# A change to a kernel

A Trainium2 kernel in raw Bass. Each change is traced through the code before it is run; then its result is given, and at the end why.

## The inputs

From the reference program:

~~~python
D_MODEL = 2048
BATCH = 1
SEQ = 256
DEPTH = 1
CHUNK = 64
EPS = 1e-6
NEG_INF = -1e30
D_MIX = D_MODEL
DIFF_WIDTH = D_MIX // 2
GMLP_WIDTH = D_MIX - DIFF_WIDTH
DIFF_HEADS = 8
DIFF_QK_DIM = DIFF_WIDTH // DIFF_HEADS // 2
DIFF_V_DIM = 2 * DIFF_QK_DIM
ROPE_DIMS = DIFF_QK_DIM // 4
ROPE_THETA = 500000.0
Q_BLOCK = 128
GMLP_GROUPS = 8
GMLP_GROUP_CH = GMLP_WIDTH // GMLP_GROUPS
GMLP_LEN = 128
Q_COLS = DIFF_HEADS * 2 * DIFF_QK_DIM
K_COLS = DIFF_HEADS * 2 * DIFF_QK_DIM
V_COLS = DIFF_HEADS * DIFF_V_DIM
U_COLS = GMLP_WIDTH
Z_COLS = GMLP_WIDTH
IN_COLS = Q_COLS + K_COLS + V_COLS + U_COLS + Z_COLS
PEER_HEADS = 8
PEER_N_KEYS = 128
PEER_N_EXPERTS = PEER_N_KEYS * PEER_N_KEYS
PEER_QUERY_DIM = 256
PEER_HALF = PEER_QUERY_DIM // 2
PEER_TOPK = 16
PEER_TOKEN_BLOCK = 128
kernel_name = "hymba_diffattn_gmlp_peer_block"
_drawn_inputs = setup_inputs
def setup_inputs(seed: int = 0) -> dict:
    key = jax.random.key(seed)
    ks = jax.random.split(key, 20)
    f32 = jnp.float32
    nrm = lambda k, shape, s: jax.random.normal(k, shape, f32) * s
    gain = lambda k, shape: 1.0 + 0.02 * jax.random.normal(k, shape, f32)
    return {
        "x": jax.random.normal(ks[0], (BATCH, SEQ, D_MODEL), f32),
        "mix_norm_g": gain(ks[1], (DEPTH, D_MODEL)),
        "w_in": nrm(ks[2], (DEPTH, D_MODEL, IN_COLS), D_MODEL ** -0.5),
        "lambda_q1": nrm(ks[3], (DEPTH, DIFF_QK_DIM), 0.1),
        "lambda_k1": nrm(ks[4], (DEPTH, DIFF_QK_DIM), 0.1),
        "lambda_q2": nrm(ks[5], (DEPTH, DIFF_QK_DIM), 0.1),
        "lambda_k2": nrm(ks[6], (DEPTH, DIFF_QK_DIM), 0.1),
        "subln_g": gain(ks[7], (DEPTH, DIFF_V_DIM)),
        "gmlp_z_norm_g": gain(ks[8], (DEPTH, GMLP_WIDTH)),
        "gmlp_w_s": nrm(ks[9], (DEPTH, GMLP_GROUPS, GMLP_LEN, GMLP_LEN), GMLP_LEN ** -0.5),
        "gmlp_b_s": gain(ks[10], (DEPTH, GMLP_GROUPS, GMLP_LEN)),
        "gmlp_out_g": gain(ks[11], (DEPTH, GMLP_WIDTH)),
        "w_out": nrm(ks[12], (DEPTH, D_MIX, D_MODEL), D_MIX ** -0.5),
        "ffn_norm_g": gain(ks[13], (DEPTH, D_MODEL)),
        "peer_w_q": nrm(ks[14], (DEPTH, D_MODEL, PEER_HEADS * PEER_QUERY_DIM), D_MODEL ** -0.5),
        "peer_sub_keys": nrm(ks[15], (DEPTH, PEER_HEADS, 2, PEER_N_KEYS, PEER_HALF), PEER_HALF ** -0.5),
        "peer_u": nrm(ks[16], (DEPTH, PEER_N_EXPERTS, D_MODEL), D_MODEL ** -0.5),
        "peer_v": nrm(ks[17], (DEPTH, PEER_N_EXPERTS, D_MODEL), 0.3),
        "final_norm_g": gain(ks[18], (D_MODEL,)),
    }
def setup_inputs(seed=0):
    import zlib
    import numpy as np
    out = dict(_drawn_inputs(seed))
    spreads = {}
    factors = {'lambda_q1': 3.294,
     'lambda_q2': 64.0,
     'subln_g': 12.623,
     'gmlp_z_norm_g': 21.557,
     'gmlp_b_s': 18.962,
     'gmlp_out_g': 10.647,
     'ffn_norm_g': 11.407,
     'final_norm_g': 8.046}
    for name, (base, spread) in spreads.items():
        noise = np.random.default_rng([zlib.crc32(name.encode()), seed]).standard_normal(out[name].shape)
        drawn = base * np.exp(spread * noise) if base else spread * noise
        out[name] = __import__('jax').numpy.asarray(drawn.astype(out[name].dtype))
    for name, factor in factors.items():
        out[name] = (out[name] * factor).astype(out[name].dtype)
    return out
~~~

## The kernel

This version passes the check below. Parts that the changes do not touch are left out, as marked.

~~~python
import math
import numpy as np
import concourse.bass as bass
from concourse import mybir
from contextlib import ExitStack
FP32 = mybir.dt.float32
FP32R = mybir.dt.float32r
U32 = mybir.dt.uint32
ALU = mybir.AluOpType
ACT = mybir.ActivationFunctionType
AX = mybir.AxisListType
P = 128
T, D = 256, 2048
TT = T // P
KT = D // P
HALF = D // 2
BANK = 512
HEADS, QK, VD = 8, 64, 128
ROT = 8
CHUNK = 64
GROUPS = 8
EPS = 1e-6
LAMBDA_INIT = 0.8 - 0.6 * math.exp(-0.3 * 0)
PH, TOPK, NKEYS = 8, 16, 128
HC = 2 * PH
FLOOR = -3.0e38
NEG = -1e30
UNIT = 1024
N_PROJ, N_OUT, N_WQ, N_U, N_V = 5 * KT, 2 * KT, 2 * HC, 2 * NKEYS, 2 * NKEYS
OUT0 = N_PROJ
WQ0 = OUT0 + N_OUT
U0 = WQ0 + N_WQ
V0 = U0 + N_U
END = V0 + N_V
RAW_SLOTS, HI_SLOTS, LO_SLOTS = 4, 4, 2
VG = 8
N_VG = NKEYS // VG
Q_, K_, V_, Z_, U_ = range(5)
COLS = {Z_: 4096, U_: 3072, Q_: 0, K_: 1024, V_: 2048}
ATT0 = 3 * KT
COMBOS = TT * HEADS
BESIDE0, BESIDE1 = ATT0, ATT0 + 2 * KT
TOK8 = 8
PIECES = HC + 2 + PH + 2 * 7 + 1
PICKS_AT = (14, 24)
GATES_AT = (10, 20)
BANK0 = (0, 4, 0, 4, 4)
SPREAD_U = (2, 4, 6, 10)
E2A = 64
PAIRS = NKEYS // 2
SPREAD1 = 32
N_B = 28
B_ALL = T // TOK8
B2 = 4
def hybrid_peer_block(nc, x, w_in, w_out, wq_t, keys_t, u_t, peer_v, ws_t, bs_t, gain_t, z_gain, out_gain,
                      subln_gain, final_gain, lambdas, rope, out):
    ctx = ExitStack()
    with ctx:
        base = (nc.sbuf_base + 63) // 64 * 64
        def at(name, off, shape, dt=FP32):
            return nc.alloc_sbuf_tensor_at(name, shape, dt, offset=base + off)
        def sem(name):
            return ctx.enter_context(nc.semaphore(name))
        KB = 1024
        store = at("store", 0, [P, NKEYS, T])
        X = at("X", 0, [P, TT, D])
        GRP = at("GRP", 16 * KB, [P, 5, TT, HALF])
        MIX = at("MIX", 56 * KB, [P, TT, D])
        QT = at("QT", 72 * KB, [P, HEADS, T])
        KTr = at("KTr", 80 * KB, [P, HEADS, T])
        PR = at("PR", 88 * KB, [P, 2, 2, T])
        AM = at("AM", 92 * KB, [P, 2, T])
        AT = at("AT", 94 * KB, [P, 2, P])
        XS = at("XS", 72 * KB, [P, TT, D])
        SQ = at("SQ", 96 * KB, [P, HALF])
        JUNK = at("JUNK", 100 * KB, [P, HALF])
        RT = at("RT", 104 * KB, [P, 4, 2 * HEADS, ROT])
        SQX = at("SQX", 88 * KB, [P, TT, D])
        ZG = at("ZG", 110 * KB, [P, HALF])
        OG = at("OG", 114 * KB, [P, HALF])
        WST = at("WST", 118 * KB, [P, GROUPS, P])
        SG = at("SG", 122 * KB, [P, VD])
        LAMV = at("LAMV", 123 * KB, [P, 4, QK])
        ROPE = at("ROPE", 124 * KB, [P, 2, TT, ROT])
        SC = at("SC", 64 * KB, [P, TT, HC, NKEYS])
        QTQ = at("QTQ", 80 * KB, [P, HC, T])
        KEYS = at("KEYS", 96 * KB, [P, HC, NKEYS])
        CAND = at("CAND", 104 * KB, [P, PH, TOPK, TOPK])
        EQ = at("EQ", 112 * KB, [P, PH, TOPK, TOPK])
# ... lines 90 to 92 left out
        BEST = at("BEST", 126 * KB, [P, PH, TOPK])
        CI = at("CI", 126 * KB + 512, [P, PH, TOPK], U32)
        CIA = at("CIA", 127 * KB, [P, PH, TOPK], U32)
        CF = at("CF", 127 * KB + 512, [P, PH, TOPK])
        ROWS = at("ROWS", 62 * KB, [P, 3, PH * TOPK])
        xT = at("xT", 128 * KB, [P, KT, 2, T], FP32R)
        ACC = at("ACC", 128 * KB, [P, TT, D])
        WHL = at("WHL", 144 * KB, [P, VG, 2, T], FP32R)
        ONES = [(at("ONE1A", 122 * KB, [P, TOK8, NKEYS]), at("ONE2A", 126 * KB, [P, TOK8, E2A])),
                (at("ONE1B", 144 * KB, [P, 2, TOK8, NKEYS]), at("ONE2B", 152 * KB, [P, 2, TOK8, NKEYS])),
                (at("ONE1C", 0, [P, TOK8, NKEYS]), at("ONE2C", 4 * KB, [P, TOK8, E2A]))]
        FG = at("FG", 0, [P, D])
        FJ = at("FJ", 8 * KB, [P, HALF])
        RAW = at("RAW", 160 * KB, [P, RAW_SLOTS, UNIT])
        HI = at("HI", 176 * KB, [P, HI_SLOTS, UNIT], FP32R)
        LO = at("LO", 192 * KB, [P, LO_SLOTS, UNIT], FP32R)
        off = [200 * KB]
        def small(name, shape, dt=FP32):
            n = 4 * int(np.prod(shape[1:]))
            t = at(name, off[0], shape, dt)
            off[0] += (n + 31) // 32 * 32
            return t
        IDENT = small("IDENT", [P, P])
        IOTA = small("IOTA", [P, NKEYS])
        EG = small("EG", [P, 3, T])
        GT = small("GT", [P, 2, KT])
        BS = small("BS", [P, GROUPS])
        SS = small("SS", [P, 10])
        GS = small("GS", [P, 2, 3, TT, GROUPS])
        LAM = small("LAM", [P, 8])
        NB = small("NB", [P, 2, 2])
        LS = small("LS", [P, 2, 2])
        RL = small("RL", [P, 2, 2])
        GM = small("GM", [P, 3, PH])
        PS = ctx.enter_context(nc.psum_tensor("PS", [P, 8, BANK], FP32))
        x1_dram = nc.dram_tensor("x1_spill", [T, D], FP32).ap()
        raw_ready = [sem(f"raw_ready{i}") for i in range(RAW_SLOTS)]
        hi_ready, used = sem("hi_ready"), sem("used")
        lo_ready = [sem(f"lo_ready{i}") for i in range(LO_SLOTS)]
# ... lines 132 to 147 left out
        x1_ready, x1_saved, x1_back = sem("x1_ready"), sem("x1_saved"), sem("x1_back")
        tile_out = sem("tile_out")
# ... lines 150 to 152 left out
        picks, picks_tr, picks_out = sem("picks"), sem("picks_tr"), sem("picks_out")
        gelus = sem("gelus")
        one1, one2, one2g, g_done, g_read = sem("one1"), sem("one2"), sem("one2g"), sem("g_done"), sem("g_read")
        w_hi, w_lo, flushed = sem("w_hi"), sem("w_lo"), sem("flushed")
# ... lines 157 to 159 left out
        N_SMALL = 10
# ... lines 161 to 163 left out
            def former(slot, count):
                sp.wait_ge(lo_ready[slot % 2], count)
            def load(n, slot, src):
                if n is not None and n >= RAW_SLOTS:
                    former(slot, n // 2 - 1)
                sp.dma_start(RAW[:, slot, :], src).then_inc(raw_ready[slot], 16)
# ... lines 170 to 197 left out
        def _(pool):
# ... lines 199 to 217 left out
            for n in range(BESIDE0 + 1, BESIDE1, 2):
                pool.wait_ge(hi_ready, n + 1)
                pool.wait_ge(used, n - (LO_SLOTS - 1))
                nc.gpsimd.tensor_tensor(LO[:, n % 2, :], RAW[:, n % 4, :], HI[:, n % 4, :].bitcast(FP32),
                                        ALU.subtract).then_inc(lo_ready[n % 2], 1)
            pool.wait_ge(tr_lo, 24)
            pool.dma_start(KEYS[:], keys_t).then_inc(keys_ready, 16)
            pool.wait_ge(x1_ready, 8)
            for tt in range(TT):
                pool.dma_start(x1_dram[tt * P:(tt + 1) * P, :], X[:, tt, :]).then_inc(x1_saved, 16)
            pool.wait_ge(x1_saved, 16 * TT)
            def weigh(rows, tokens, batch):
                pool.wait_ge(one2, batch)
                width = rows.shape[-1]
                nc.gpsimd.tensor_tensor(rows, rows, EG[:, 2, tokens].unsqueeze(2).broadcast_to([P, TOK8, width]),
                                        ALU.mult).then_inc(one2g, 1)
            with pool.Fori(0, N_B) as b:
                weigh(ONES[0][1][:], bass.ds(b * TOK8, TOK8), b + 1)
            pool.wait_ge(used, V0)
            for tt in range(TT):
                pool.dma_start(ACC[:, tt, :], x1_dram[tt * P:(tt + 1) * P, :]).then_inc(x1_back, 16)
            for b in range(N_B, B_ALL):
                weigh(ONES[1][1][:, b % 2], slice(b * TOK8, (b + 1) * TOK8), b + 1)
            with pool.Fori(0, N_B) as b:
                weigh(ONES[2][1][:], bass.ds(b * TOK8, TOK8), b + (B_ALL + 1))
            pool.wait_ge(g_read, B_ALL + N_B)
            pool.wait_ge(used, V0 + 16 * 9)
            pool.dma_start(FG[:], final_gain.broadcast_to([P, D])).then_inc(fg_ready, 16)
        @block.scalar
        def _(act):
            def hi_part(slot):
                nc.scalar.activation(HI[:, slot, :], RAW[:, slot, :], ACT.Copy).then_inc(hi_ready, 1)
            def hi(n):
                act.wait_ge(raw_ready[n % 4], 16 * (n // RAW_SLOTS + 1))
                if n >= HI_SLOTS:
                    act.wait_ge(used, n - (HI_SLOTS - 1))
                hi_part(n % 4)
            def hi_at(it, per, u):
                act.wait_ge(raw_ready[u % 4], it * (4 * per) + 16 * (u // 4 + 1))
                act.wait_ge(used, it * per + (u - (HI_SLOTS - 1)))
                hi_part(u % 4)
            n_sums = [0]
            def squares(src, col, junk):
                if n_sums[0]:
                    act.wait_ge(sums, n_sums[0])
                n_sums[0] += 1
                nc.scalar.activation(junk, src, ACT.Square, accum_out=SS[:, col:col + 1]).then_inc(sums, 1)
            def root(count, dst):
                act.wait_ge(means, count)
                nc.scalar.activation(dst, dst, ACT.Sqrt).then_inc(roots, 1)
# ... lines 268 to 295 left out
            def heads_out(b):
                act.wait_ge(qk_tr, b + 1)
                nc.scalar.activation((QT, KTr)[b // 4][:, 2 * (b % 4):2 * (b % 4) + 2, :],
                                     PS[:, 4 + b % 4, :].rearrange("p (a b) -> p a b", a=2), ACT.Copy).then_inc(qk_out, 1)
# ... lines 300 to 316 left out
            def head_out(c):
                tt, h = divmod(c, HEADS)
                act.wait_ge(pv_done, c + 1)
                nc.scalar.activation(MIX[:, tt, h * VD:(h + 1) * VD], PS[:, 3, 0:VD], ACT.Copy).then_inc(pv_out, 1)
# ... lines 321 to 371 left out
            def gelu(pair, count):
                act.wait_ge(tile_out, count)
                part = store[:, bass.ds(pair * 2, 2), :]
                nc.scalar.activation(part, part, ACT.Gelu_apprx_tanh).then_inc(gelus, 1)
            def first_scores_out(tt):
                for b in range(4):
                    act.wait_ge(sc_done, 4 * tt + b + 1)
                    nc.scalar.activation(SC[:, tt, 4 * b:4 * b + 4, :],
                                         PS[:, 4 + b, :].rearrange("p (a b) -> p a b", b=NKEYS), ACT.Copy).then_inc(sc_out, 1)
            def picks_to_rows(tt):
                act.wait_ge(picks_tr, tt + 1)
                nc.scalar.activation(EG[:, :, tt * P:(tt + 1) * P],
                                     PS[:, 7 - tt, 0:3 * P].rearrange("p (a b) -> p a b", b=P), ACT.Copy).then_inc(picks_out, 1)
            def pair_hi(i):
                for r in range(4):
                    hi_at(i, 4, U0 + r)
# ... lines 388 to 401 left out
            gelu(PAIRS - 1, HC + NKEYS)
            def weight_hi(g, s):
                act.wait_ge(used, g * 16 + (V0 - 16 + 9 + s))
                nc.scalar.activation(WHL[:, s, 0, :], store[:, bass.ds(g * VG + s, 1), :].rearrange("p a t -> p (a t)"),
                                     ACT.Copy).then_inc(w_hi, 1)
            for u in range(4):
                hi(V0 + u)
            act.wait_ge(g_read, B_ALL)
            for s in range(4):
                weight_hi(0, s)
            def values(g, first=False, last=False, spread=False):
                for u in range(16):
                    if not (first and u < 4):
                        hi_at(g, 16, V0 + u)
                    if u < 4:
                        weight_hi(g, u + 4)
                    if u >= 12 and not last:
                        if spread and u == 12:
                            act.wait_ge(g_read, g * B2 + B_ALL)
                        weight_hi(g + 1, u - 12)
            values(0, first=True)
            with act.Fori(1, E2A // VG) as g:
                values(g, spread=True)
            with act.Fori(E2A // VG, N_VG - 1) as g:
                values(g)
            values(N_VG - 1, last=True)
            act.wait_ge(flushed, 8 * N_VG - 4)
            act.wait_ge(fg_ready, 16)
            for tt in range(TT):
# ... lines 431 to 438 left out
        def _(dve):
            chain = [0]
            v = nc.vector
            def link(ins):
                chain[0] += 1
                ins.then_inc(dve_chain, 1)
                dve.wait_ge(dve_chain, chain[0])
            def split(u):
                v.tensor_tensor(LO[:, u % 2, :], RAW[:, u % 4, :], HI[:, u % 4, :].bitcast(FP32),
                                ALU.subtract).then_inc(lo_ready[u % 2], 1)
            def lo(n):
                if BESIDE0 <= n < BESIDE1 and n % 2:
                    return
                dve.wait_ge(hi_ready, n + 1)
                if n >= LO_SLOTS:
                    dve.wait_ge(used, n - (LO_SLOTS - 1))
                split(n)
            def lo_at(it, per, u):
                dve.wait_ge(hi_ready, it * per + (u + 1))
                dve.wait_ge(used, it * per + (u - (LO_SLOTS - 1)))
                split(u)
            def mean(dst, src, n):
                v.tensor_scalar(dst, src, 1.0 / n, EPS, ALU.mult, ALU.add).then_inc(means, 1)
# ... lines 462 to 472 left out
            def scale_rows(tt):
                v.tensor_scalar(XS[:, tt, :], X[:, tt, :], SS[:, 8 + tt:9 + tt], None, ALU.mult).then_inc(rows_ready, 1)
# ... lines 475 to 488 left out
            def group_sums(rows, which, tt):
                link(v.tensor_tensor(SQ[:], rows, rows, ALU.mult))
                link(v.tensor_reduce(GS[:, which, 0, tt, :], SQ[:].rearrange("p (a b) -> p a b", b=P), AX.X, ALU.add))
            def group_scale(rows, which, tt, gain):
                link(v.reciprocal(GS[:, which, 2, tt, :], GS[:, which, 1, tt, :]))
                by = rows.rearrange("p (a b) -> p a b", b=P)
                link(v.tensor_tensor(by, by, GS[:, which, 2, tt, :].unsqueeze(2).broadcast_to([P, 8, P]), ALU.mult))
                return v.tensor_tensor(by, by, gain, ALU.mult)
# ... lines 497 to 507 left out
            def minus_lambda():
                maps = SQ[:, 0:2 * QK].rearrange("p (a b) -> p a b", a=2)
                link(v.tensor_tensor(maps, LAMV[:, 0:4:2, :], LAMV[:, 1:4:2, :], ALU.mult))
                v.tensor_reduce(LAM[:, 0:2], maps, AX.X, ALU.add).then_inc(lam_sums, 1)
# ... lines 512 to 591 left out
            def residual(g, b):
                tt, c = divmod(b, 2)
                cols = slice(g * UNIT + c * BANK, g * UNIT + (c + 1) * BANK)
                v.tensor_tensor(X[:, tt, cols], PS[:, 4 * g + b, :], X[:, tt, cols], ALU.add).then_inc(x1_ready, 1)
# ... lines 596 to 610 left out
            def add_halves(dst, bank):
                v.tensor_reduce(dst, PS[:, bank, :].rearrange("p (a t) -> p t a", a=2), AX.X, ALU.add).then_inc(tile_out, 1)
            def query(c):
                dve.wait_ge(used, WQ0 + 2 * c + 2)
                add_halves(QTQ[:, c, :], c % 2)
# ... lines 616 to 664 left out
            def score(j, bank, units):
                dve.wait_ge(used, units)
                add_halves(store[:, bass.ds(j, 1), :].rearrange("p a t -> p (a t)"), bank)
# ... lines 668 to 673 left out
            def piece(i):
                tt = 0 if done[0] < PIECES else 1
                if done[tt] < PIECES:
                    next(pieces[tt])
                    done[tt] += 1
            for i in range(1, SPREAD1):
                for r in range(4):
                    lo_at(i, 4, U0 + r)
# ... lines 682 to 685 left out
                    if i >= 2:
                        piece(i)
            assert done == [PIECES, PIECES]
            dve.wait_ge(picks_out, TT)
            def one_hot(dst, row, tokens, j0, signal):
                width = dst.shape[-1]
                v.tensor_tensor(dst, IOTA[:, j0:j0 + width].unsqueeze(1).broadcast_to([P, TOK8, width]),
                                EG[:, row, tokens].unsqueeze(2).broadcast_to([P, TOK8, width]),
                                ALU.is_equal).then_inc(signal, 1)
            def rows_of(which, b, j0, count):
                dve.wait_ge(g_done, count)
                one_hot(ONES[which][0][:], 0, bass.ds(b * TOK8, TOK8), 0, one1)
                one_hot(ONES[which][1][:], 1, bass.ds(b * TOK8, TOK8), j0, one2)
            def apply_gates(b, bank, j0, count):
                dve.wait_ge(g_done, count)
                part = store[:, j0:j0 + E2A, bass.ds(b * TOK8, TOK8)]
                v.tensor_tensor(part, part, PS[:, bank, :].rearrange("p (t j) -> p j t", t=TOK8), ALU.mult).then_inc(g_read, 1)
            def pair(i, before=None, after=None):
                for r in range(4):
                    lo_at(i, 4, U0 + r)
                    if r == 0 and before:
                        before()
                    if r == 1:
                        score(i * 2 - 1, 1, i * 4 + U0)
                    if r == 2 and after:
                        after()
                    if r == 3:
                        score(i * 2, 0, i * 4 + (U0 + 2))
            def first_rows():
                one_hot(ONES[0][0][:], 0, slice(0, TOK8), 0, one1)
                one_hot(ONES[0][1][:], 1, slice(0, TOK8), 0, one2)
            pair(SPREAD1, after=first_rows)
            dve.wait_ge(gelus, SPREAD1)
            with dve.Fori(SPREAD1 + 1, SPREAD1 + N_B) as i:
                pair(i, before=lambda: apply_gates(i - (SPREAD1 + 1), 2, 0, i - SPREAD1),
                     after=lambda: rows_of(0, i - SPREAD1, 0, i - SPREAD1))
            pair(SPREAD1 + N_B, before=lambda: apply_gates(N_B - 1, 2, 0, N_B))
            with dve.Fori(SPREAD1 + N_B + 1, PAIRS) as i:
                pair(i)
            score(NKEYS - 1, 1, V0)
            for u in range(2):
                lo(V0 + u)
            def all_rows(b):
                if b >= N_B + 2:
                    dve.wait_ge(g_done, b - 1)
                for row, signal in ((0, one1), (1, one2)):
                    one_hot(ONES[1][row][:, b % 2], row, slice(b * TOK8, (b + 1) * TOK8), 0, signal)
            dve.wait_ge(g_done, N_B)
            all_rows(N_B)
            all_rows(N_B + 1)
            dve.wait_ge(gelus, PAIRS)
            for b in range(N_B, B_ALL):
                dve.wait_ge(g_done, b + 1)
                part = store[:, :, b * TOK8:(b + 1) * TOK8]
                v.tensor_tensor(part, part, PS[:, 2 * (b - N_B):2 * (b - N_B) + 2, :].rearrange("p a (t j) -> p j (a t)", t=4),
                                ALU.mult).then_inc(g_read, 1)
                if b + 2 < B_ALL:
                    all_rows(b + 2)
            dve.wait_ge(g_read, B_ALL)
            def weight_lo(g, s):
                dve.wait_ge(w_hi, g * VG + (s + 1))
                v.tensor_tensor(WHL[:, s, 1, :], store[:, bass.ds(g * VG + s, 1), :].rearrange("p a t -> p (a t)"),
                                WHL[:, s, 0, :].bitcast(FP32), ALU.subtract).then_inc(w_lo, 1)
            def flush(g, h, b, onto_first):
                dve.wait_ge(used, g * 16 + (V0 + 8 * h + 8))
                tt, c = divmod(b, 2)
                cols = slice(h * UNIT + c * BANK, h * UNIT + (c + 1) * BANK)
                if not onto_first:
                    dve.wait_ge(flushed, g * 8 + (4 * h + b - 7))
                v.tensor_tensor(ACC[:, tt, cols], PS[:, 4 * h + b, :], ACC[:, tt, cols], ALU.add).then_inc(flushed, 1)
            def values(g, first=False, second=False, last=False, spread=False):
                for u in range(16):
                    if not (first and u < 2):
                        lo_at(g, 16, V0 + u)
                    if u < 4:
                        weight_lo(g, u + 4)
                    if u >= 12 and not last:
                        if spread and u == 12:
                            apply_gates(g * B2 + (3 - B2), 0, E2A, g * B2 + B_ALL)
                        weight_lo(g + 1, u - 12)
                    if 1 <= u <= 4 and not first:
                        flush(g - 1, 1, u - 1, second)
                    if 9 <= u <= 12:
                        flush(g, 0, u - 9, first)
                    if spread and u in SPREAD_U:
                        s = SPREAD_U.index(u)
                        rows_of(2, g * B2 + (s - B2), E2A, g * B2 + (B_ALL - B2 + s))
                    if spread and u - 2 in SPREAD_U[:3]:
                        s = SPREAD_U.index(u - 2)
                        apply_gates(g * B2 + (s - B2), 4 + s, E2A, g * B2 + (B_ALL - B2 + s + 1))
            for s in range(4):
                weight_lo(0, s)
            dve.wait_ge(x1_back, 16 * TT)
            values(0, first=True)
            values(1, second=True, spread=True)
            with dve.Fori(2, E2A // VG) as g:
                values(g, spread=True)
            with dve.Fori(E2A // VG, N_VG - 1) as g:
                values(g)
            values(N_VG - 1, last=True)
# ... lines 786 to 797 left out
        def _(pe):
# ... lines 799 to 806 left out
            def row_unit(u, bank, high, low, first, last, free=None):
                h, l = HI[:, u % 4, :], LO[:, u % 2, :]
                for tt in range(TT):
                    if free:
                        free(tt)
                    for c in range(2):
                        cols = slice(c * BANK, (c + 1) * BANK)
                        mm(PS[:, bank + 2 * tt + c, :], high(tt), h[:, cols], start=first, stop=False)
                        mm(PS[:, bank + 2 * tt + c, :], high(tt), l[:, cols], start=False, stop=False)
                    for c in range(2):
                        cols = slice(c * BANK, (c + 1) * BANK)
                        ins = mm(PS[:, bank + 2 * tt + c, :], low(tt), h[:, cols], start=False, stop=last)
                ins.then_inc(used, 1)
            def column_unit(u, bank, ready=None):
                for kk in range(KT // 2):
                    k = (KT // 2) * (u % 2) + kk
                    cols = slice(kk * P, (kk + 1) * P)
                    if ready:
                        ready(k)
                    if kk:
                        mm(PS[:, bank, 0:T], LO[:, u % 2, cols], xT[:, k, 0, :], start=False, stop=False)
                    ins = mm(PS[:, bank, :], HI[:, u % 4, cols], xT[:, k].rearrange("p a t -> p (a t)"),
                             start=k == 0, stop=k == KT - 1)
                    if not kk:
                        ins = mm(PS[:, bank, 0:T], LO[:, u % 2, cols], xT[:, k, 0, :], start=False, stop=False)
                ins.then_inc(used, 1)
            def x_part(k, part):
                return lambda tt: xT[:, k, part, tt * P:(tt + 1) * P]
            def lo_wait(n):
                pe.wait_ge(lo_ready[n % 2], n // 2 + 1)
# ... lines 837 to 887 left out
                            def free(tt):
                                pe.wait_ge(evac, 4 * Z_ + 2 * tt + 2)
# ... lines 890 to 939 left out
            for u in range(N_WQ):
                lo_wait(WQ0 + u)
                if u % 2 == 0 and u >= 4:
                    pe.wait_ge(tile_out, u // 2 - 1)
                column_unit(u, (u // 2) % 2, (lambda k: pe.wait_ge(tr_lo, 16 + max(2, k // 2 + 1))) if u < 2 else None)
            def pair(i):
                for r in range(4):
                    pe.wait_ge(lo_ready[r % 2], i * 2 + ((U0 + r) // 2 + 1))
                    if r % 2 == 0:
                        pe.wait_ge(tile_out, i * 2 + (HC + r // 2 - 1))
                    column_unit(r, r // 2)
            def picks_transposed(tt):
                pe.wait_ge(picks, tt + 1)
                for r in range(3):
                    last = nc.tensor.transpose(PS[:, 7 - tt, r * P:(r + 1) * P], ROWS[:, r, :], IDENT[:])
                last.then_inc(picks_tr, 1)
            pair(0)
            pe.wait_ge(tile_out, HC)
# ... lines 958 to 975 left out
            def spread(rows, bank, count, free):
                pe.wait_ge(one1, count)
                pe.wait_ge(one2g, count)
                if free is not None:
                    pe.wait_ge(g_read, free)
                width = rows[1].shape[-1]
                per = BANK // width
                for t in range(TOK8):
                    last = mm(PS[:, bank + t // per, (t % per) * width:(t % per + 1) * width], rows[0][:, t, :],
                              rows[1][:, t, :], start=True, stop=True)
                last.then_inc(g_done, 1)
            pair(SPREAD1)
            spread([r[:] for r in ONES[0]], 2, 1, None)
            with pe.Fori(SPREAD1 + 1, SPREAD1 + N_B) as i:
                pair(i)
                spread([r[:] for r in ONES[0]], 2, i - (SPREAD1 - 1), i - SPREAD1)
            with pe.Fori(SPREAD1 + N_B, PAIRS) as i:
                pair(i)
            pe.wait_ge(tile_out, HC + NKEYS)
            pe.wait_ge(g_read, N_B)
            for b in range(N_B, B_ALL):
                spread([r[:, b % 2] for r in ONES[1]], 2 * (b - N_B), b + 1, None)
            def values(g, first=False, spreads=False):
                for u in range(16):
                    h, jj = divmod(u, VG)
                    pe.wait_ge(lo_ready[u % 2], g * 8 + ((V0 + u) // 2 + 1))
                    if h == 0:
                        pe.wait_ge(w_lo, g * VG + (jj + 1))
                    if jj == 0 and not first:
                        pe.wait_ge(flushed, g * 8 + (4 * h - 4))
                        if spreads and h:
                            pe.wait_ge(g_read, g * B2 + (B_ALL - 1))
                    if jj == 0 and not first and not h:
                        pe.wait_ge(g_read, (g - 1) * B2 + B_ALL if spreads else B_ALL + N_B)
                    row_unit(u, 4 * h, lambda tt: WHL[:, jj, 0, tt * P:(tt + 1) * P],
                             lambda tt: WHL[:, jj, 1, tt * P:(tt + 1) * P], jj == 0, jj == VG - 1)
                    if spreads and u in SPREAD_U:
                        s = SPREAD_U.index(u)
                        bank = 4 + s if s < 3 else 0
                        pe.wait_ge(flushed, g * 8 + (s - 3 if s < 3 else 1))
                        spread([r[:] for r in ONES[2]], bank, g * B2 + (B_ALL - B2 + s + 1), None)
            pe.wait_ge(g_read, B_ALL)
            values(0, first=True)
            with pe.Fori(1, E2A // VG) as g:
                values(g, spreads=True)
            with pe.Fori(E2A // VG, N_VG) as g:
                values(g)
def kernel(**inputs):
    import concourse.bacc as bacc
    from concourse.bass_utils import run_bass_kernel_spmd
    a = {k: np.asarray(w) for k, w in inputs.items()}
    inv = (500000.0 ** (-np.arange(0, 2 * ROT, 2, dtype=np.float32) / np.float32(2 * ROT))).astype(np.float32)
    ang = np.arange(T, dtype=np.float32)[:, None] * inv[None, :]
    rope = np.stack([np.cos(ang), np.sin(ang)]).astype(np.float32)
    arrays = {
        "x": a["x"].reshape(T, D),
        "w_in": a["w_in"][0],
        "w_out": a["w_out"][0],
        "wq_t": a["peer_w_q"][0].reshape(KT, P, HC, P).transpose(2, 1, 0, 3).reshape(HC, P, D),
        "keys_t": a["peer_sub_keys"][0].transpose(3, 0, 1, 2).reshape(P, HC, NKEYS),
        "u_t": a["peer_u"][0].reshape(NKEYS, NKEYS, KT, P).transpose(1, 3, 2, 0).reshape(NKEYS, P, D),
        "peer_v": a["peer_v"][0],
        "ws_t": a["gmlp_w_s"][0].transpose(2, 0, 1),
        "bs_t": a["gmlp_b_s"][0].T,
        "gain_t": np.stack([a["mix_norm_g"][0].reshape(KT, P), a["ffn_norm_g"][0].reshape(KT, P)]).transpose(2, 0, 1),
        "z_gain": a["gmlp_z_norm_g"].reshape(1, HALF),
        "out_gain": a["gmlp_out_g"].reshape(1, HALF),
        "subln_gain": a["subln_g"].reshape(1, VD),
        "final_gain": a["final_norm_g"].reshape(1, D),
        "lambdas": np.concatenate([a["lambda_q1"], a["lambda_k1"], a["lambda_q2"], a["lambda_k2"]], axis=1),
        "rope": rope.reshape(2, TT, P, ROT).transpose(2, 0, 1, 3),
    }
    arrays = {k: np.ascontiguousarray(w) for k, w in arrays.items()}
    nc = bacc.Bacc("TRN2", target_bir_lowering=False, num_devices=1)
    args = [nc.dram_tensor(k, w.shape, mybir.dt.from_np(w.dtype), kind="ExternalInput").ap() for k, w in arrays.items()]
    out = nc.dram_tensor("out", [T, D], FP32, kind="ExternalOutput").ap()
    hybrid_peer_block(nc, *args, out)
    got = run_bass_kernel_spmd(nc, [arrays], core_ids=[0]).results[0]["out"]
    return got.reshape(1, T, D)
~~~

## The check

Each version is built for the chip and then run in the instruction-level simulator with its race detector on. The run must end, and the outputs must be finite and agree with the reference within bounds. A version can fail by a data race, a semaphore race, a deadlock, NaN or inf, wrong values, a read of memory that it has not written, or a refusal by the build. The simulator fills memory that was never written with NaN and refuses most reads of bytes that still belong to an earlier tile.

## Change 1, to the kernel above

~~~diff
--- before.py
+++ after.py
@@ -35,23 +35,23 @@
 RAW_SLOTS, HI_SLOTS, LO_SLOTS = 4, 4, 2
 VG = 8
 N_VG = NKEYS // VG
+SPREAD_BANK = [(4, s % 2) if s < VG // 2 else (0, s % 2) for s in range(VG)]
 Q_, K_, V_, Z_, U_ = range(5)
 COLS = {Z_: 4096, U_: 3072, Q_: 0, K_: 1024, V_: 2048}
 ATT0 = 3 * KT
 COMBOS = TT * HEADS
 BESIDE0, BESIDE1 = ATT0, ATT0 + 2 * KT
-TOK8 = 8
+TOKB = 4
+N_BATCH = T // TOKB
+E2A = NKEYS // 2
 PIECES = HC + 2 + PH + 2 * 7 + 1
 PICKS_AT = (14, 24)
+BESIDE_CHOICE = 2
 GATES_AT = (10, 20)
 BANK0 = (0, 4, 0, 4, 4)
-SPREAD_U = (2, 4, 6, 10)
-E2A = 64
 PAIRS = NKEYS // 2
-SPREAD1 = 32
-N_B = 28
-B_ALL = T // TOK8
-B2 = 4
+SPREAD1 = PAIRS - N_BATCH // 2
+SPREAD2 = N_BATCH // VG
 def hybrid_peer_block(nc, x, w_in, w_out, wq_t, keys_t, u_t, peer_v, ws_t, bs_t, gain_t, z_gain, out_gain,
                       subln_gain, final_gain, lambdas, rope, out):
     ctx = ExitStack()
@@ -98,9 +98,6 @@
         xT = at("xT", 128 * KB, [P, KT, 2, T], FP32R)
         ACC = at("ACC", 128 * KB, [P, TT, D])
         WHL = at("WHL", 144 * KB, [P, VG, 2, T], FP32R)
-        ONES = [(at("ONE1A", 122 * KB, [P, TOK8, NKEYS]), at("ONE2A", 126 * KB, [P, TOK8, E2A])),
-                (at("ONE1B", 144 * KB, [P, 2, TOK8, NKEYS]), at("ONE2B", 152 * KB, [P, 2, TOK8, NKEYS])),
-                (at("ONE1C", 0, [P, TOK8, NKEYS]), at("ONE2C", 4 * KB, [P, TOK8, E2A]))]
         FG = at("FG", 0, [P, D])
         FJ = at("FJ", 8 * KB, [P, HALF])
         RAW = at("RAW", 160 * KB, [P, RAW_SLOTS, UNIT])
@@ -124,6 +121,8 @@
         LS = small("LS", [P, 2, 2])
         RL = small("RL", [P, 2, 2])
         GM = small("GM", [P, 3, PH])
+        ONE1 = small("ONE1", [P, TOKB, NKEYS])
+        ONE2 = small("ONE2", [P, TOKB, E2A])
         PS = ctx.enter_context(nc.psum_tensor("PS", [P, 8, BANK], FP32))
         x1_dram = nc.dram_tensor("x1_spill", [T, D], FP32).ap()
         raw_ready = [sem(f"raw_ready{i}") for i in range(RAW_SLOTS)]
@@ -225,22 +224,17 @@
             pool.wait_ge(x1_ready, 8)
             for tt in range(TT):
                 pool.dma_start(x1_dram[tt * P:(tt + 1) * P, :], X[:, tt, :]).then_inc(x1_saved, 16)
-            pool.wait_ge(x1_saved, 16 * TT)
-            def weigh(rows, tokens, batch):
-                pool.wait_ge(one2, batch)
-                width = rows.shape[-1]
-                nc.gpsimd.tensor_tensor(rows, rows, EG[:, 2, tokens].unsqueeze(2).broadcast_to([P, TOK8, width]),
-                                        ALU.mult).then_inc(one2g, 1)
-            with pool.Fori(0, N_B) as b:
-                weigh(ONES[0][1][:], bass.ds(b * TOK8, TOK8), b + 1)
-            pool.wait_ge(used, V0)
-            for tt in range(TT):
-                pool.dma_start(ACC[:, tt, :], x1_dram[tt * P:(tt + 1) * P, :]).then_inc(x1_back, 16)
-            for b in range(N_B, B_ALL):
-                weigh(ONES[1][1][:, b % 2], slice(b * TOK8, (b + 1) * TOK8), b + 1)
-            with pool.Fori(0, N_B) as b:
-                weigh(ONES[2][1][:], bass.ds(b * TOK8, TOK8), b + (B_ALL + 1))
-            pool.wait_ge(g_read, B_ALL + N_B)
+            with pool.Fori(BESIDE_CHOICE, SPREAD1) as i:
+                for r in (1, 3):
+                    pool.wait_ge(hi_ready, i * 4 + (U0 + r + 1))
+                    pool.wait_ge(used, i * 4 + (U0 + r - (LO_SLOTS - 1)))
+                    nc.gpsimd.tensor_tensor(LO[:, r % 2, :], RAW[:, r, :], HI[:, r, :].bitcast(FP32),
+                                            ALU.subtract).then_inc(lo_ready[r % 2], 1)
+            for of_both in (0, N_BATCH):
+                with pool.Fori(0, N_BATCH) as b:
+                    pool.wait_ge(one2, b + (of_both + 1))
+                    nc.gpsimd.tensor_tensor(ONE2[:], ONE2[:], EG[:, 2, bass.ds(b * TOKB, TOKB)].unsqueeze(2)
+                                            .broadcast_to([P, TOKB, E2A]), ALU.mult).then_inc(one2g, 1)
             pool.wait_ge(used, V0 + 16 * 9)
             pool.dma_start(FG[:], final_gain.broadcast_to([P, D])).then_inc(fg_ready, 16)
         @block.scalar
@@ -399,32 +393,43 @@
             with act.Fori(SPREAD1, PAIRS) as i:
                 pair_hi(i)
                 gelu(i - 1, i * 2 + HC)
-            gelu(PAIRS - 1, HC + NKEYS)
             def weight_hi(g, s):
                 act.wait_ge(used, g * 16 + (V0 - 16 + 9 + s))
                 nc.scalar.activation(WHL[:, s, 0, :], store[:, bass.ds(g * VG + s, 1), :].rearrange("p a t -> p (a t)"),
                                      ACT.Copy).then_inc(w_hi, 1)
-            for u in range(4):
+            for u in range(3):
                 hi(V0 + u)
-            act.wait_ge(g_read, B_ALL)
+            act.wait_ge(x1_saved, 16 * TT)
+            act.wait_ge(used, V0)
             for s in range(4):
+                act.wait_ge(g_read, N_BATCH)
                 weight_hi(0, s)
-            def values(g, first=False, last=False, spread=False):
-                for u in range(16):
-                    if not (first and u < 4):
-                        hi_at(g, 16, V0 + u)
-                    if u < 4:
+            for tt in range(TT):
+                act.dma_start(ACC[:, tt, :], x1_dram[tt * P:(tt + 1) * P, :]).then_inc(x1_back, 16)
+            gelu(PAIRS - 1, HC + NKEYS)
+            def values(g, first=False, late=False, next_late=False):
+                for u in range(2 * VG):
+                    if not (first and u < 3):
+                        hi_at(g, 2 * VG, V0 + u)
+                    if late and u == 2:
+                        act.wait_ge(g_read, 2 * N_BATCH)
+                        for s in range(4):
+                            weight_hi(g, s)
+                    if late and u == 3:
+                        for s in range(4, 8):
+                            weight_hi(g, s)
+                    if not late and u < 4:
                         weight_hi(g, u + 4)
-                    if u >= 12 and not last:
-                        if spread and u == 12:
-                            act.wait_ge(g_read, g * B2 + B_ALL)
+                    if u >= 12 and not next_late:
                         weight_hi(g + 1, u - 12)
             values(0, first=True)
-            with act.Fori(1, E2A // VG) as g:
-                values(g, spread=True)
-            with act.Fori(E2A // VG, N_VG - 1) as g:
+            with act.Fori(1, SPREAD2 - 1) as g:
                 values(g)
-            values(N_VG - 1, last=True)
+            values(SPREAD2 - 1, next_late=True)
+            values(SPREAD2, late=True)
+            with act.Fori(SPREAD2 + 1, N_VG - 1) as g:
+                values(g)
+            values(N_VG - 1, next_late=True)
             act.wait_ge(flushed, 8 * N_VG - 4)
             act.wait_ge(fg_ready, 16)
             for tt in range(TT):
@@ -678,70 +683,46 @@
                     done[tt] += 1
             for i in range(1, SPREAD1):
                 for r in range(4):
-                    lo_at(i, 4, U0 + r)
+                    if r % 2 == 0 or i < BESIDE_CHOICE:
+                        lo_at(i, 4, U0 + r)
                     if r == 1:
                         score(2 * i - 1, 1, 4 * i + U0)
                     if r == 3:
                         score(2 * i, 0, 4 * i + U0 + 2)
-                    if i >= 2:
+                    if i >= BESIDE_CHOICE:
                         piece(i)
             assert done == [PIECES, PIECES]
             dve.wait_ge(picks_out, TT)
-            def one_hot(dst, row, tokens, j0, signal):
+            def one_hot(dst, row, b, count, j0, signal):
                 width = dst.shape[-1]
-                v.tensor_tensor(dst, IOTA[:, j0:j0 + width].unsqueeze(1).broadcast_to([P, TOK8, width]),
-                                EG[:, row, tokens].unsqueeze(2).broadcast_to([P, TOK8, width]),
+                dve.wait_ge(g_done, count)
+                v.tensor_tensor(dst[:], IOTA[:, j0:j0 + width].unsqueeze(1).broadcast_to([P, TOKB, width]),
+                                EG[:, row, bass.ds(b * TOKB, TOKB)].unsqueeze(2).broadcast_to([P, TOKB, width]),
                                 ALU.is_equal).then_inc(signal, 1)
-            def rows_of(which, b, j0, count):
-                dve.wait_ge(g_done, count)
-                one_hot(ONES[which][0][:], 0, bass.ds(b * TOK8, TOK8), 0, one1)
-                one_hot(ONES[which][1][:], 1, bass.ds(b * TOK8, TOK8), j0, one2)
-            def apply_gates(b, bank, j0, count):
-                dve.wait_ge(g_done, count)
-                part = store[:, j0:j0 + E2A, bass.ds(b * TOK8, TOK8)]
-                v.tensor_tensor(part, part, PS[:, bank, :].rearrange("p (t j) -> p j t", t=TOK8), ALU.mult).then_inc(g_read, 1)
-            def pair(i, before=None, after=None):
+            def apply_gates(b, bank, half, j0, count):
+                dve.wait_ge(g_done, count + 1)
+                part = store[:, j0:j0 + E2A, bass.ds(b * TOKB, TOKB)]
+                v.tensor_tensor(part, part, PS[:, bank, half * 256:half * 256 + TOKB * E2A]
+                                .rearrange("p (t j) -> p j t", t=TOKB), ALU.mult).then_inc(g_read, 1)
+            def pair(i, first=False):
                 for r in range(4):
                     lo_at(i, 4, U0 + r)
-                    if r == 0 and before:
-                        before()
+                    b = (i - SPREAD1) * 2 + r // 2
+                    if r % 2 == 0:
+                        if first and r == 2:
+                            dve.wait_ge(gelus, SPREAD1)
+                        if not (first and r == 0):
+                            apply_gates(b - 1, 2, (r // 2 + 1) % 2, 0, b - 1)
+                        one_hot(ONE1, 0, b, b, 0, one1)
+                    else:
+                        one_hot(ONE2, 1, b, b, 0, one2)
                     if r == 1:
                         score(i * 2 - 1, 1, i * 4 + U0)
-                    if r == 2 and after:
-                        after()
                     if r == 3:
                         score(i * 2, 0, i * 4 + (U0 + 2))
-            def first_rows():
-                one_hot(ONES[0][0][:], 0, slice(0, TOK8), 0, one1)
-                one_hot(ONES[0][1][:], 1, slice(0, TOK8), 0, one2)
-            pair(SPREAD1, after=first_rows)
-            dve.wait_ge(gelus, SPREAD1)
-            with dve.Fori(SPREAD1 + 1, SPREAD1 + N_B) as i:
-                pair(i, before=lambda: apply_gates(i - (SPREAD1 + 1), 2, 0, i - SPREAD1),
-                     after=lambda: rows_of(0, i - SPREAD1, 0, i - SPREAD1))
-            pair(SPREAD1 + N_B, before=lambda: apply_gates(N_B - 1, 2, 0, N_B))
-            with dve.Fori(SPREAD1 + N_B + 1, PAIRS) as i:
+            pair(SPREAD1, first=True)
+            with dve.Fori(SPREAD1 + 1, PAIRS) as i:
                 pair(i)
-            score(NKEYS - 1, 1, V0)
-            for u in range(2):
-                lo(V0 + u)
-            def all_rows(b):
-                if b >= N_B + 2:
-                    dve.wait_ge(g_done, b - 1)
-                for row, signal in ((0, one1), (1, one2)):
-                    one_hot(ONES[1][row][:, b % 2], row, slice(b * TOK8, (b + 1) * TOK8), 0, signal)
-            dve.wait_ge(g_done, N_B)
-            all_rows(N_B)
-            all_rows(N_B + 1)
-            dve.wait_ge(gelus, PAIRS)
-            for b in range(N_B, B_ALL):
-                dve.wait_ge(g_done, b + 1)
-                part = store[:, :, b * TOK8:(b + 1) * TOK8]
-                v.tensor_tensor(part, part, PS[:, 2 * (b - N_B):2 * (b - N_B) + 2, :].rearrange("p a (t j) -> p j (a t)", t=4),
-                                ALU.mult).then_inc(g_read, 1)
-                if b + 2 < B_ALL:
-                    all_rows(b + 2)
-            dve.wait_ge(g_read, B_ALL)
             def weight_lo(g, s):
                 dve.wait_ge(w_hi, g * VG + (s + 1))
                 v.tensor_tensor(WHL[:, s, 1, :], store[:, bass.ds(g * VG + s, 1), :].rearrange("p a t -> p (a t)"),
@@ -753,36 +734,46 @@
                 if not onto_first:
                     dve.wait_ge(flushed, g * 8 + (4 * h + b - 7))
                 v.tensor_tensor(ACC[:, tt, cols], PS[:, 4 * h + b, :], ACC[:, tt, cols], ALU.add).then_inc(flushed, 1)
-            def values(g, first=False, second=False, last=False, spread=False):
-                for u in range(16):
-                    if not (first and u < 2):
-                        lo_at(g, 16, V0 + u)
+            def values(g, first=False, second=False, spread=True, late=False, next_late=False):
+                for u in range(2 * VG):
+                    lo_at(g, 2 * VG, V0 + u)
+                    if u % 2 == 0 and (spread or late and u == 0):
+                        b = g * VG + u // 2
+                        s = (u // 2 - 1) % VG
+                        if first and u == 0:
+                            apply_gates(N_BATCH - 1, 2, 1, 0, N_BATCH - 1)
+                        else:
+                            if first and u == 2:
+                                dve.wait_ge(gelus, PAIRS)
+                            apply_gates(b - 1, *SPREAD_BANK[s], E2A, b + (N_BATCH - 1))
+                        if spread:
+                            one_hot(ONE1, 0, b, b + N_BATCH, 0, one1)
+                    if u % 2 and spread:
+                        one_hot(ONE2, 1, g * VG + u // 2, g * VG + (N_BATCH + u // 2), E2A, one2)
+                    if u == 0 and (first or late):
+                        if first:
+                            score(NKEYS - 1, 1, V0)
+                        for s in range(4):
+                            weight_lo(g, s)
                     if u < 4:
                         weight_lo(g, u + 4)
-                    if u >= 12 and not last:
-                        if spread and u == 12:
-                            apply_gates(g * B2 + (3 - B2), 0, E2A, g * B2 + B_ALL)
+                    if u >= 12 and not next_late:
                         weight_lo(g + 1, u - 12)
-                    if 1 <= u <= 4 and not first:
-                        flush(g - 1, 1, u - 1, second)
-                    if 9 <= u <= 12:
-                        flush(g, 0, u - 9, first)
-                    if spread and u in SPREAD_U:
-                        s = SPREAD_U.index(u)
-                        rows_of(2, g * B2 + (s - B2), E2A, g * B2 + (B_ALL - B2 + s))
-                    if spread and u - 2 in SPREAD_U[:3]:
-                        s = SPREAD_U.index(u - 2)
-                        apply_gates(g * B2 + (s - B2), 4 + s, E2A, g * B2 + (B_ALL - B2 + s + 1))
-            for s in range(4):
-                weight_lo(0, s)
-            dve.wait_ge(x1_back, 16 * TT)
+                    if u % 2 and u < VG and not first:
+                        flush(g - 1, 1, u // 2, second)
+                    if u % 2 and u > VG:
+                        if first and u == VG + 1:
+                            dve.wait_ge(x1_back, 16 * TT)
+                        flush(g, 0, u // 2 - 4, first)
             values(0, first=True)
-            values(1, second=True, spread=True)
-            with dve.Fori(2, E2A // VG) as g:
-                values(g, spread=True)
-            with dve.Fori(E2A // VG, N_VG - 1) as g:
+            values(1, second=True)
+            with dve.Fori(2, SPREAD2 - 1) as g:
                 values(g)
-            values(N_VG - 1, last=True)
+            values(SPREAD2 - 1, next_late=True)
+            values(SPREAD2, spread=False, late=True)
+            with dve.Fori(SPREAD2 + 1, N_VG - 1) as g:
+                values(g, spread=False)
+            values(N_VG - 1, spread=False, next_late=True)
             for b in range(4):
                 flush(N_VG - 1, 1, b, False)
             dve.wait_ge(sums, 10)
@@ -942,12 +933,23 @@
                 if u % 2 == 0 and u >= 4:
                     pe.wait_ge(tile_out, u // 2 - 1)
                 column_unit(u, (u // 2) % 2, (lambda k: pe.wait_ge(tr_lo, 16 + max(2, k // 2 + 1))) if u < 2 else None)
-            def pair(i):
+            def spread(bank, half, count, again=True):
+                pe.wait_ge(one1, count + 1)
+                pe.wait_ge(one2g, count + 1)
+                if again:
+                    pe.wait_ge(g_read, count - 1)
+                for t in range(TOKB):
+                    last = mm(PS[:, bank, half * 256 + t * E2A:half * 256 + (t + 1) * E2A], ONE1[:, t, :], ONE2[:, t, :],
+                              start=True, stop=True)
+                last.then_inc(g_done, 1)
+            def pair(i, spreads=False, first=False):
                 for r in range(4):
                     pe.wait_ge(lo_ready[r % 2], i * 2 + ((U0 + r) // 2 + 1))
                     if r % 2 == 0:
                         pe.wait_ge(tile_out, i * 2 + (HC + r // 2 - 1))
                     column_unit(r, r // 2)
+                    if spreads and r % 2 == 0:
+                        spread(2, r // 2, (i - SPREAD1) * 2 + r // 2, again=not first)
             def picks_transposed(tt):
                 pe.wait_ge(picks, tt + 1)
                 for r in range(3):
@@ -973,53 +975,35 @@
             picks_transposed(1)
             for i in range(PICKS_AT[1], SPREAD1):
                 pair(i)
-            def spread(rows, bank, count, free):
-                pe.wait_ge(one1, count)
-                pe.wait_ge(one2g, count)
-                if free is not None:
-                    pe.wait_ge(g_read, free)
-                width = rows[1].shape[-1]
-                per = BANK // width
-                for t in range(TOK8):
-                    last = mm(PS[:, bank + t // per, (t % per) * width:(t % per + 1) * width], rows[0][:, t, :],
-                              rows[1][:, t, :], start=True, stop=True)
-                last.then_inc(g_done, 1)
-            pair(SPREAD1)
-            spread([r[:] for r in ONES[0]], 2, 1, None)
-            with pe.Fori(SPREAD1 + 1, SPREAD1 + N_B) as i:
-                pair(i)
-                spread([r[:] for r in ONES[0]], 2, i - (SPREAD1 - 1), i - SPREAD1)
-            with pe.Fori(SPREAD1 + N_B, PAIRS) as i:
-                pair(i)
-            pe.wait_ge(tile_out, HC + NKEYS)
-            pe.wait_ge(g_read, N_B)
-            for b in range(N_B, B_ALL):
-                spread([r[:, b % 2] for r in ONES[1]], 2 * (b - N_B), b + 1, None)
-            def values(g, first=False, spreads=False):
-                for u in range(16):
+            pair(SPREAD1, spreads=True, first=True)
+            with pe.Fori(SPREAD1 + 1, PAIRS) as i:
+                pair(i, spreads=True)
+            pe.wait_ge(tile_out, HC + NKEYS - 1)
+            def values(g, first=False, spreads=True):
+                for u in range(2 * VG):
                     h, jj = divmod(u, VG)
-                    pe.wait_ge(lo_ready[u % 2], g * 8 + ((V0 + u) // 2 + 1))
+                    pe.wait_ge(lo_ready[u % 2], g * VG + ((V0 + u) // 2 + 1))
                     if h == 0:
                         pe.wait_ge(w_lo, g * VG + (jj + 1))
                     if jj == 0 and not first:
                         pe.wait_ge(flushed, g * 8 + (4 * h - 4))
-                        if spreads and h:
-                            pe.wait_ge(g_read, g * B2 + (B_ALL - 1))
-                    if jj == 0 and not first and not h:
-                        pe.wait_ge(g_read, (g - 1) * B2 + B_ALL if spreads else B_ALL + N_B)
+                    if jj == 0 and first and h == 0:
+                        pe.wait_ge(tile_out, HC + NKEYS)
+                    if jj == 0 and spreads:
+                        pe.wait_ge(g_read, g * VG + (N_BATCH + 4 * h))
                     row_unit(u, 4 * h, lambda tt: WHL[:, jj, 0, tt * P:(tt + 1) * P],
                              lambda tt: WHL[:, jj, 1, tt * P:(tt + 1) * P], jj == 0, jj == VG - 1)
-                    if spreads and u in SPREAD_U:
-                        s = SPREAD_U.index(u)
-                        bank = 4 + s if s < 3 else 0
-                        pe.wait_ge(flushed, g * 8 + (s - 3 if s < 3 else 1))
-                        spread([r[:] for r in ONES[2]], bank, g * B2 + (B_ALL - B2 + s + 1), None)
-            pe.wait_ge(g_read, B_ALL)
+                    if spreads and u % 2 == 0:
+                        s = u // 2
+                        if s in (0, 4) and not (first and s == 0):
+                            pe.wait_ge(flushed, g * 8 + (s - 3))
+                        spread(*SPREAD_BANK[s], g * VG + (N_BATCH + s))
             values(0, first=True)
-            with pe.Fori(1, E2A // VG) as g:
-                values(g, spreads=True)
-            with pe.Fori(E2A // VG, N_VG) as g:
+            with pe.Fori(1, SPREAD2) as g:
                 values(g)
+            pe.wait_ge(g_read, 2 * N_BATCH)
+            with pe.Fori(SPREAD2, N_VG) as g:
+                values(g, spreads=False)
 def kernel(**inputs):
     import concourse.bacc as bacc
     from concourse.bass_utils import run_bass_kernel_spmd
~~~

### Trace

1. Hunks in order.
- Constants: `TOKB=4`, `N_BATCH=64`, `E2A=64`, `SPREAD1=64-32=32`, `SPREAD2=8`, `BESIDE_CHOICE=2`; `SPREAD_BANK` is (4,0),(4,1),(4,0),(4,1),(0,0),(0,1),(0,0),(0,1).
- Buffers: `ONES` goes; `ONE1` and `ONE2` come from `small`.
- Pool: the `x1_saved` wait and ACC loads go; odd LO splits for pairs 2..31 arrive; 128 weighings of `ONE2`.
- Act: three early `hi`, waits on `x1_saved`, `used`, `g_read`, ACC loads, late `gelu`, late weights for group 8.
- DVE: `one_hot`, `apply_gates`, `pair`, `values` rewritten.
- PE: `spread` takes bank and half, and runs after even units; new waits on `flushed`, `g_read`, `tile_out`.

2. Space in bytes past 200 KB: 512+512+3072+128+32+64+384+32+32+32+32+96 = 4928. `ONE1` adds 2048 and `ONE2` 1024: 8000. The end is base + 212800. The Trainium skill's SBUF page puts usable space at about 208 KiB, 212992. A base up to 192 fits; its value is not printed. Some risk stays here, without evidence of failure.

3. Pool's splits. `U0=144`, divisible by 4, so `RAW[:, r, :]` and `HI[:, r, :]` are the right slots. Can its `lo_ready[1]` increments mix with DVE's? Unit (2,1) waits `used >= U0+8`, so pair 1 has been consumed, with DVE's last odd increment. On return, DVE's `lo_at(32,4,U0+1)` waits `used >= U0+128`, which covers Pool's unit (31,3). LO slot 1 is reused only after the PE read, for i=16 as well: `used >= U0+64` at r=1. RAW is read after `hi_ready`, hence after the load. DVE skips exactly r=1,3 for i>=2. Each unit has one writer.

4. Was the removed Pool `x1_saved` wait protecting something else? It preceded the reload of ACC; act now has `act.wait_ge(x1_saved, 16 * TT)` and `act.wait_ge(used, V0)` before that DMA. The first ends the DRAM writes, the second ends reads of `xT` under ACC and WHL. Score writes over X were never ordered by a wait on Pool's own queue unless left-out lines carry it; those are unchanged.

5. First trip of pair 32. DVE r=0 writes ONE1 for batch 0 (`g_done >= 0`); r=1 waits `used >= U0+128`, met by pairs 0..31, and writes ONE2. PE runs unit 0, then `spread(2,0,0)` waits `one1 >= 1` and `one2g >= 1`. Pool waits `one2 >= 1`. No circle. DVE r=1 then scores tile 63, giving `tile_out=80`; act's `gelu(31, 80)` follows `pair_hi(32)`, whose largest wait is `used >= U0+128`. So `gelus >= 32` at r=2 is reachable, and covers tiles 0..63. `apply_gates(0,2,0,0,0)` waits `g_done >= 1`.

6. Batch 1: DVE r=3 needs `used >= U0+130`; PE has finished units 0 and 1 before unit 2 and spread 1. Met. Middle trip i=48: r=0 has b=32, gates batch 31 from half 1, matching where r=2 of i=47 put it; waits `g_done >= 32`. Last, i=63 r=2: b=63, gates 62 from half 0. Batch 63 remains, in half 1.

7. Does PE write bank 2 while DVE reads its other half? `spread` waits only `g_read >= count-1`, one short of the preceding batch. But DVE issues `apply_gates(b-1)` before `one_hot(ONE1, 0, b, ...)`, and PE waits `one1 >= b+1`, fired on the latter's completion. The Trainium skill's PSUM page calls the VectorE queue strict FIFO, and the vector page describes a drain before the next operation starts. The read is over before the write; this concerns a finished read, not a same-engine read after write. The same half's batch b-2 is covered by `g_read` directly.

8. ONE1 and ONE2 are single buffered. DVE's rewrite for b waits `g_done >= b`, so matmul b-1 has ended, and Pool's scaling before that via `one2g`. Row counts: Pool's second loop waits `one2 >= 65..128`, with tokens from `b * TOKB` restarting at 0. Rows match.

9. Entry to values. Act does hi of V0..V0+2, waits `used >= V0`, then `g_read >= 64`. Could DVE need act first? DVE u=0 needs `hi_ready >= V0+1` and `g_done >= 64`, both available; it gates batch 63, writes ONE1, scores tile 127, then waits for `w_hi`. Act's weights 0..3 depend on none of the later items; `gelu(63, 144)` is served by that score, then weight 4. PE first waits `tile_out >= 143`, then in unit 0 `144` and `g_read >= 64`, so banks 0, 1 and 2 are free. No deadlock.

10. Values 0, phase two: `spread(4,0,64)` needs `one2 >= 65`, from DVE u=1 (`used >= V0`). At u=2 `gelus >= 64` precedes any gate on tiles 64..127. u=3 needs `hi_ready >= V0+4`; act's fourth hi waits `used >= V0+0`. At u=8 PE waits `g_read >= 68`; DVE gates batch 67 (count 68) at its u=8, needing only `used >= V0+7`.

11. Bank 4 against accumulators, group g=3. Units 0..7 fill banks 0..3 while spreads use bank 4; `flushed >= 21` is flush(2,1,0), done by DVE at u=1 after `used >= V0+48`. Units 8..15 fill 4..7 while spreads use bank 0; `flushed >= 25` is flush(3,0,0) at DVE u=9, whose `used >= V0+56` precedes spread 4. So `start=True` never clears an open group's bits. Next group's unit 0 waits `g_read >= 96`, the batch read from (0,1) at DVE u=0 of g=4, and `flushed >= 28`. All agree. In group 0, `x1_back` comes before flush 0; its DMAs were issued before act's gelu.

12. Group 7 prepares no weights. Group 8: PE waits `g_read >= 128`; DVE u=0 gates batch 63 with `g_done >= 128`, then waits `w_hi` 65..69. Act must pass hi u=0..3: the largest wait is `used >= V0+128`, met by groups 0..7. Raw unit 131 needs only the split of unit 127. Act's weights wait up to `used >= V0+128` too. No circle. Weight counts stay 8 per group in order on both engines; `flush` indices are unchanged, 8 per group. Does weight_lo read stale gated store? It follows `w_hi`, which follows act's `g_read` wait.

13. FG overwrites bytes 0..8 KB after `used >= V0+144`; tiles 0..7 were consumed for group 0, and no ONES buffer lives there now. SP's loop and the choice pieces are left out in part and unchanged by the diff.

14. No count disagrees. The riskiest access is PE's write to one half of bank 2 or 4 beside DVE's read of the other half; `pe.wait_ge(one1, count + 1)` closes it through DVE's order. The remaining doubt is the 192-byte margin and how the detector treats that order. The forecast is a pass.

Verdict before the run: it passes the check (chance of passing: 80 in 100).

### Result

The version passed the check.

## Why change 1 passed

A near version was refused by the build:

~~~text
AssertionError: tensor_tensor on nc.gpsimd: is_equal with in0 dt.float32, in1 dt.float32 and out dt.float32 has no Pool-engine datapath: with a floating-point out the Pool engine runs only pow, or add, subtract and mult on floating-point inputs (neuron-cc: NCC_IBIR766 "the Pool engine only supports pow/add/subtract/mult for float TensorTensor", or NCC_IXCG966 / NCC_IXCG083 when in0 is a 32- or 64-bit integer); use nc.vector.tensor_tensor
  line 1039, in kernel: hybrid_peer_block(nc, *args, out)
  line 196, in hybrid_peer_block: @block.gpsimd
  line 243, in _: rows_of_e2(b, 0, b)
[cut]
~~~

From that version to this one:

~~~diff
--- before.py
+++ after.py
@@ -231,17 +231,9 @@
                     nc.gpsimd.tensor_tensor(LO[:, r % 2, :], RAW[:, r, :], HI[:, r, :].bitcast(FP32),
                                             ALU.subtract).then_inc(lo_ready[r % 2], 1)
-            def rows_of_e2(b, j0, count):
-                pool.wait_ge(g_done, count)
-                tokens = bass.ds(b * TOKB, TOKB)
-                e2, gate = (EG[:, r, tokens].unsqueeze(2).broadcast_to([P, TOKB, E2A]) for r in (1, 2))
-                nc.gpsimd.tensor_tensor(ONE2[:], IOTA[:, j0:j0 + E2A].unsqueeze(1).broadcast_to([P, TOKB, E2A]), e2,
-                                        ALU.is_equal).then_inc(one2, 1)
-                pool.wait_ge(one2, count + 1)
-                nc.gpsimd.tensor_tensor(ONE2[:], ONE2[:], gate, ALU.mult).then_inc(one2g, 1)
-            pool.wait_ge(picks_out, TT)
-            with pool.Fori(0, N_BATCH) as b:
-                rows_of_e2(b, 0, b)
-            with pool.Fori(0, N_BATCH) as b:
-                rows_of_e2(b, E2A, b + N_BATCH)
+            for of_both in (0, N_BATCH):
+                with pool.Fori(0, N_BATCH) as b:
+                    pool.wait_ge(one2, b + (of_both + 1))
+                    nc.gpsimd.tensor_tensor(ONE2[:], ONE2[:], EG[:, 2, bass.ds(b * TOKB, TOKB)].unsqueeze(2)
+                                            .broadcast_to([P, TOKB, E2A]), ALU.mult).then_inc(one2g, 1)
             pool.wait_ge(used, V0 + 16 * 9)
             pool.dma_start(FG[:], final_gain.broadcast_to([P, D])).then_inc(fg_ready, 16)
@@ -702,9 +694,10 @@
             assert done == [PIECES, PIECES]
             dve.wait_ge(picks_out, TT)
-            def rows_of_e1(b, count):
+            def one_hot(dst, row, b, count, j0, signal):
+                width = dst.shape[-1]
                 dve.wait_ge(g_done, count)
-                v.tensor_tensor(ONE1[:], IOTA[:].unsqueeze(1).broadcast_to([P, TOKB, NKEYS]),
-                                EG[:, 0, bass.ds(b * TOKB, TOKB)].unsqueeze(2).broadcast_to([P, TOKB, NKEYS]),
-                                ALU.is_equal).then_inc(one1, 1)
+                v.tensor_tensor(dst[:], IOTA[:, j0:j0 + width].unsqueeze(1).broadcast_to([P, TOKB, width]),
+                                EG[:, row, bass.ds(b * TOKB, TOKB)].unsqueeze(2).broadcast_to([P, TOKB, width]),
+                                ALU.is_equal).then_inc(signal, 1)
             def apply_gates(b, bank, half, j0, count):
                 dve.wait_ge(g_done, count + 1)
@@ -715,11 +708,13 @@
                 for r in range(4):
                     lo_at(i, 4, U0 + r)
+                    b = (i - SPREAD1) * 2 + r // 2
                     if r % 2 == 0:
-                        b = (i - SPREAD1) * 2 + r // 2
                         if first and r == 2:
                             dve.wait_ge(gelus, SPREAD1)
                         if not (first and r == 0):
                             apply_gates(b - 1, 2, (r // 2 + 1) % 2, 0, b - 1)
-                        rows_of_e1(b, b)
+                        one_hot(ONE1, 0, b, b, 0, one1)
+                    else:
+                        one_hot(ONE2, 1, b, b, 0, one2)
                     if r == 1:
                         score(i * 2 - 1, 1, i * 4 + U0)
@@ -753,5 +748,7 @@
                             apply_gates(b - 1, *SPREAD_BANK[s], E2A, b + (N_BATCH - 1))
                         if spread:
-                            rows_of_e1(b, b + N_BATCH)
+                            one_hot(ONE1, 0, b, b + N_BATCH, 0, one1)
+                    if u % 2 and spread:
+                        one_hot(ONE2, 1, g * VG + u // 2, g * VG + (N_BATCH + u // 2), E2A, one2)
                     if u == 0 and (first or late):
                         if first:
~~~

The fragile place is the work split for `ONE2`. It needs a comparison against `IOTA` and then a product with the gate row of `EG`.

The near version put both on Pool. The build stopped at `rows_of_e2(b, 0, b)`. Its message says that with a floating-point out the Pool engine runs only `pow`, or add, subtract and mult on floating-point inputs. That rule comes from the message. The differing lines are the `ALU.is_equal` inside `rows_of_e2` and its replacement by `one_hot(ONE2, 1, b, b, 0, one2)` and `one_hot(ONE2, 1, g * VG + u // 2, ...)` on `v`. Pool keeps `ALU.mult` here and `ALU.subtract` for the odd LO units, both on the allowed list. The kernel before the change also compared on `v` and only multiplied on Pool.

The move shifts the ordering too. `dve.wait_ge(g_done, count)` now guards the overwrite of `ONE2`. `pool.wait_ge(one2, b + (of_both + 1))` holds the scaling until the comparison is complete. `pe.wait_ge(one2g, count + 1)` holds the matmuls. PE's write beside DVE's gate read in the same bank is held by `pe.wait_ge(one1, count + 1)`, because `apply_gates(b - 1, ...)` stands earlier in DVE's FIFO. No run of a version lacking these waits is shown.

On a chip. No chip run of this version is shown, and a pass in the simulator leaves that open.

The trace in hindsight. The forecast was right. Step 7 decided it, with step 11 for banks 0 and 4.

Step 10, "needing only `used >= V0+7`": false. At u=8 `lo_at` also waits `hi_ready >= V0+9`, and `apply_gates` waits `g_done >= 68`, reached by the spread after unit 6.

Step 12, "Group 7 prepares no weights": false. `next_late` skips only group 8's first four; `weight_hi(7, 4)` to `weight_hi(7, 7)` still run.

Neither alters the outcome. Step 8 checked counts on Pool but never whether its operation is allowed, the point on which the near version fell. Step 14 names "bank 2 or 4" and omits bank 0, which has the same pattern. The result settles the 192-byte margin and the detector doubt. Steps 4 and 13 leaned on left-out lines.

To carry over. When elementwise work is divided between VectorE and Pool, check each instruction, ALU operation and dtype against what the build allows on Pool (here, for `tensor_tensor` on floats, add, subtract, mult or pow, not `is_equal`), then recheck the semaphores that carry the shared buffer between the engines.
